# A change to a kernel

A Trainium2 kernel in raw Bass. Each change is traced through the code before it is run; then its result is given, and at the end why.

## The inputs

From the reference program:

~~~python
D_MODEL = 1024
BATCH = 1
SEQ = 512
DEPTH = 2
CHUNK = 64
HEAD_DIM = 64
NORM_EPS = 1e-6
D_RWKV = D_MODEL // 2
N_RWKV_HEADS = D_RWKV // HEAD_DIM
D_CONV = D_MODEL // 2
CONV_WIDTH = 31
LORA_DECAY = 64
LORA_ICLR = 64
LORA_GATE = 128
GN_EPS = 1e-5 * HEAD_DIM
CONV_LN_EPS = 1e-5
COLS_RWKV = 3 * D_RWKV + LORA_DECAY + LORA_ICLR + LORA_GATE
COLS_A = COLS_RWKV + 2 * D_CONV
N_FOX_HEADS = D_MODEL // HEAD_DIM
D_FOX = N_FOX_HEADS * HEAD_DIM
COLS_C = 4 * D_FOX + N_FOX_HEADS
Q_BLOCK = 128
D_FF = 2816
N_A_LAYERS = (DEPTH + 1) // 2
N_C_LAYERS = DEPTH // 2
GRID_W = 64
ROPE_THETA = 10000.0
EPS = 1e-6
MLA_HEADS = 6
MLA_NOPE = 64
MLA_ROPE = 32
MLA_V = 64
MLA_Q_RANK = 256
MLA_KV_RANK = 128
GQA_HEADS = 6
GQA_KV_HEADS = 2
GQA_DIM = 64
GMLP_GROUPS = 4
GMLP_DIM = 64
GMLP_CHUNK = 128
W_A = MLA_HEADS * MLA_V
W_B = GQA_HEADS * GQA_DIM
W_C = GMLP_GROUPS * GMLP_DIM
D_MIX = W_A + W_B + W_C
D_IN = 1568
MEM_TOKENS = 256
MEM_HEADS = 4
MEM_DIM = 128
CONV_W = 3
def setup_inputs(seed=0):
    out = dict(first_inputs(seed))
    for name, value in second_inputs(seed + 1).items():
        if name != "x":
            out[name + "_2"] = value
    return out
def setup_inputs(seed=0):
    import zlib
    import numpy as np
    out = dict(_drawn_inputs(seed))
    spreads = {}
    factors = {'a_lnx_g': 5.072,
     'c_q_norm_g': 7.198,
     'c_k_norm_g': 7.938,
     'mla_q_norm_2': 8.0,
     'gqa_q_norm_2': 8.0,
     'gqa_k_norm_2': 8.0,
     'gmlp_v_norm_2': 5.163,
     'gmlp_b_s_2': 5.412,
     'mem_x_norm_2': 8.0,
     'mem_kv_norm_2': 8.0,
     'ffn_conv_b_2': 8.0}
    for name, (base, spread) in spreads.items():
        noise = np.random.default_rng([zlib.crc32(name.encode()), seed]).standard_normal(out[name].shape)
        drawn = base * np.exp(spread * noise) if base else spread * noise
        out[name] = __import__('jax').numpy.asarray(drawn.astype(out[name].dtype))
    for name, factor in factors.items():
        out[name] = (out[name] * factor).astype(out[name].dtype)
    return out
~~~

## The kernel

This version passes the check below. Parts that the changes do not touch are left out, as marked.

~~~python
from contextlib import ExitStack
import numpy as np
import concourse.bass as bass
from concourse import mybir
ALU = mybir.AluOpType
ACT = mybir.ActivationFunctionType
AX = mybir.AxisListType
F32 = mybir.dt.float32
F32R = mybir.dt.float32r
P128 = 128
T = 512
TT = T // P128
# ... lines 13 to 15 left out
FT = FF // P128
# ... lines 17 to 55 left out
def build(nc, dram, out, phases, final=True):
    ctx = ExitStack()
    with ctx:
# ... lines 59 to 65 left out
        X = sb("X", [128, DT, T])
# ... lines 67 to 73 left out
        WK = sb("WK", [128, 38, T])
# ... lines 75 to 77 left out
        OMU = sb("OMU", [128, 18])
        CON = sb("CON", [128, NCON])
        ST = sb("ST", [128, 3, 64])
        AS = sb("AS", [128, 4, 8])
        NRM = sb("NRM", [128, 2, TT])
        PST = sb("PST", [128, 2, TT])
        PS = ctx.enter_context(nc.psum_tensor("PS", [128, 8, 512], F32))
# ... lines 85 to 88 left out
        def S(name):
            if name not in sems:
                sems[name] = ctx.enter_context(nc.semaphore(name))
            return sems[name]
# ... lines 93 to 97 left out
        ident, ones, blk = con("ident"), con("ones"), con("blk")
# ... lines 99 to 129 left out
        def panels(eng, where, body, start=0, count=None):
# ... lines 131 to 154 left out
        def split_hi(act, slot, half, m):
# ... lines 156 to 158 left out
            nc.scalar.activation(WHI[:, slot, :], RAW[:, slot, :], ACT.Copy).then_inc(S("w_hi"), 1)
        def split_lo(dve, slot, half, m):
            dve.wait_ge(S("w_hi"), m + 1)
            nc.vector.tensor_tensor(WLO[:, slot, :], RAW[:, slot, :], WHI[:, slot, :].bitcast(F32), ALU.subtract).then_inc(S("w_lo"), 1)
        def ahead(split, eng, p, s_):
            if isinstance(p.N, int) and p.N + s_ + 2 >= NT:
                return
            split(eng, p.nslot(s_), p.nhalf(s_) + 1, p.N + (s_ + 2))
# ... lines 167 to 169 left out
        def bank(slot, i=0):
            return PS[:, 4 * slot + i, :]
        def feature_hi(pe, p, s_, hi, ks, first, i=0, n=T, fresh=None):
# ... lines 173 to 187 left out
        def feature_piece(pe, p, s_, hi, lo, ks, first, last, i=0, n=T, fresh=None):
# ... lines 189 to 260 left out
        def token_piece(pe, p, s_, hi, lo, ks, cols, first, last, tiles=TT):
# ... lines 262 to 285 left out
        def norm_square(act, pos, k):
            wait_x(act, pos, k)
            if pos < len(plan):
                gain = input_gain(*plan[pos][:2])
                nc.scalar.activation(WK_R[:, XHI + k, :], X[:, k, :], ACT.Copy, scale=gain(k)).then_inc(S("norm_hi"), 1)
            nc.scalar.activation(SC[:, k, :], X[:, k, :], ACT.Square).then_inc(S("norm_squares"), 1)
# ... lines 292 to 320 left out
        def running(dve, name, at, squares, sq_at, d):
            if 0 < d < DT - 1:
                dve.wait_ge(S(squares), sq_at + d + 1)
                if d > 1:
                    dve.wait_ge(S(name), at + d - 1)
                nc.vector.tensor_tensor(SC[:, 0, :], SC[:, 0, :], SC[:, d, :], ALU.add).then_inc(S(name), 1)
        def early(pos):
            return pos > 0 and plan[pos - 1][0] in ("mixb", "mem", "ffnc")
        def late(pos):
            return pos < len(plan) and plan[pos][0] == "ffn" and not early(pos)
# ... lines 331 to 333 left out
        def norm_root(act, n, P0):
            act.wait_ge(S("norm_sum"), n + 1)
            nc.scalar.activation(NRM[:, 0, :], PS[:, 4 * (1 - P0 % 2) + 3, 0:T:128], ACT.Sqrt, bias=eps[:, 0:1], scale=1.0 / D).then_inc(S("norm_root"), 1)
# ... lines 337 to 342 left out
        def norm_act(act, pos, n, P0):
# ... lines 344 to 346 left out
            if not early(pos):
# ... lines 348 to 353 left out
        def norm_copy(act, n, P0):
            act.wait_ge(S("norm_spread"), n + 1)
            nc.scalar.activation(RS[:, 1, :], PS[:, 4 * (1 - P0 % 2) + 2, :], ACT.Copy).then_inc(S("norm_rs"), 1)
        early_before = [0]
        for pos in range(len(plan) + 1):
            early_before.append(early_before[-1] + early(pos))
        def norm_recip(dve, n):
            dve.wait_ge(S("norm_root"), n + 1)
            nc.vector.reciprocal(NRM[:, 1, :], NRM[:, 0, :]).then_inc(S("norm_recip"), 1)
        def norm_dve(dve, n, gain):
            for k in range(DT):
                dve.wait_ge(S("norm_hi"), DT * n + k + 1)
                nc.vector.scalar_tensor_tensor(out=H_LO[:, k, :], in0=X[:, k, :], scalar=gain(k), in1=WK_R[:, XHI + k, :].bitcast(F32),
# ... lines 367 to 386 left out
        def out_product(pe, kind, p, hi, lo, fresh, between=None):
# ... lines 388 to 411 left out
        def joint_pool(pool, pos):
# ... lines 413 to 418 left out
            else:
                pool.wait_ge(S("at_pv"), b["unit"] + 8 * TT)
# ... lines 421 to 446 left out
        def joint_act(act, pos):
            act.wait_ge(S("joint_done"), joints[pos] + 1)
            nc.scalar.activation(joint_kept, PS[:, joint_bank(pos), :], ACT.Copy).then_inc(S("joint_copied"), 1)
        def mem_pool(pool):
            pool.wait_ge(S("piece_done"), 2 * FT)
            pool.dma_start(mem_raw, dram["m_mem"]).then_inc(S("mem_loaded"), 16)
# ... lines 453 to 461 left out
        def mem_act(act, where, d):
            if d == 1:
                act.wait_ge(S("mem_loaded"), 16)
                nc.scalar.activation(mem_squares, mem_raw, ACT.Square).then_inc(S("mem_squares"), 1)
            if d == 4:
                act.wait_ge(S("mem_sum"), 1)
                nc.scalar.activation(mem_root, PS[:, mem_sum_bank(where), 0:MEM], ACT.Sqrt, bias=eps[:, 0:1], scale=1.0 / D).then_inc(S("mem_root"), 1)
        def mem_dve(dve, d):
# ... lines 470 to 475 left out
            if d == 5:
                dve.wait_ge(S("mem_root"), 1)
                nc.vector.reciprocal(mem_recip, mem_root).then_inc(S("mem_recip"), 1)
# ... lines 479 to 483 left out
        def post_pe(pe, kind, where, m, hi, lo, fresh):
# ... lines 485 to 500 left out
            else:
                for _ in range(3):
                    pe.matmul(PS[:, 4 * last.slot + 3, :], ident, con("reset"), start=True, stop=True)
# ... lines 504 to 507 left out
        def post_act(act, kind, where, m, pos, gain):
            n = len(out_pieces(kind))
            for d in range(DT):
# ... lines 511 to 517 left out
                if d < DT - 1:
                    nc.scalar.activation(F[:, d, :], bank(p.slot), ACT.Copy, scale=gain(d)).then_inc(S("panel_out"), 1)
# ... lines 520 to 523 left out
            nc.scalar.activation(PST[:, 0, :], PS[:, 4 * p.slot + 1, 0:T:128], ACT.Sqrt, bias=eps[:, 0:1], scale=1.0 / D).then_inc(S("post_root"), 1)
            nc.scalar.activation(F[:, DT - 1, :], bank(p.slot), ACT.Copy, scale=gain(DT - 1)).then_inc(S("panel_out"), 1)
        def post_dve(dve, kind, where, m):
            last = len(out_pieces(kind)) - 1
            for d in range(DT):
                p = out_panel(where, d)
                for s_ in range(last):
                    ahead(split_lo, dve, p, s_)
                running(dve, "post_running", (DT - 2) * m, "post_squares", DT * m, d - 1)
                if d < DT - 1:
                    ahead(split_lo, dve, p, last)
# ... lines 535 to 537 left out
            nc.vector.reciprocal(PST[:, 1, :], PST[:, 0, :]).then_inc(S("post_recip"), 1)
            ahead(split_lo, dve, p, last)
            dve.wait_ge(S("post_spread"), m + 1)
            def add(k):
                dve.wait_ge(S("post_scaled"), DT * m + k + 1)
                nc.vector.tensor_tensor(X[:, k, :], X[:, k, :], F[:, k, :], ALU.add).then_inc(S("x_post"), 1)
# ... lines 544 to 569 left out
        def res_dve(dve, kind, where, after):
            for d in range(DT):
                p, last = out_panel(where, d), len(out_pieces(kind)) - 1
                for s_ in range(last):
                    ahead(split_lo, dve, p, s_)
                out_done(dve, p, kind)
                nc.vector.tensor_tensor(X[:, d, :], X[:, d, :], bank(p.slot), ALU.add).then_inc(S("panel_out"), 1)
                if after:
                    running(dve, "norm_running", (DT - 2) * early_before[after[0]], "norm_squares", DT * after[1], d - 1)
                ahead(split_lo, dve, p, last)
        def parts_act(act, made, at, n, hi0):
            for k in range(n):
                made(act, k)
                nc.scalar.activation(WK_R[:, hi0 + k, :], H[:, k, :], ACT.Copy).then_inc(S("mix_hi"), 1)
        def parts_dve(dve, at, n, hi0):
            for k in range(n):
                dve.wait_ge(S("mix_hi"), at + k + 1)
# ... lines 587 to 594 left out
        def ffn_pe(pe, n, b):
            g = group(b, "ffn", 0)
            panels(pe, g, lambda p: first_tiles(pe, p, b["norm"], 2), 0, 1)
            if b["norm"] == 0:
                pe.wait_ge(S("const_loaded"), 16)
            if late(b["norm"]):
                second_tiles(pe, ffn_panel(b, 1), ffn_panel(b, 0), b["norm"])
                panels(pe, g, lambda p: two_tiles(pe, p), 2)
            else:
                panels(pe, g, lambda p: two_tiles(pe, p), 1)
        def ffn_act(act, n, b):
            apart = late(b["norm"])
            def one(p):
# ... lines 608 to 622 left out
                nc.scalar.activation(at_tile(WK_R, 8, p.e), at_tile(HID, 0, p.e), ACT.Copy).then_inc(S("hidden_hi"), 1)
            panels(act, group(b, "ffn", 0), one, 0, 2)
            panels(act, group(b, "ffn", 0), one, 2)
        def ffn_dve(dve, n, b):
            apart = late(b["norm"])
            def one(p):
                first, second = p.is_first(), isinstance(p.e, int) and p.e == 1
                gate, up = SC[:, p.slot, :], SC[:, 2 + p.slot, :]
                if not (apart and second):
                    ahead(split_lo, dve, p, 0)
                if apart and first:
                    norm_tree(dve, b["norm"])
                    ahead(split_lo, dve, p, 1)
                    norm_recip(dve, b["norm"])
                    ahead(split_lo, dve, ffn_panel(b, 1), 0)
# ... lines 638 to 641 left out
                if not (apart and first):
                    ahead(split_lo, dve, p, 1)
                dve.wait_ge(S("piece_done"), p.N + 2)
                nc.vector.tensor_tensor(up, bank(p.slot, 1), RS[:, 1, :], ALU.mult).then_inc(S("panel_out"), 1)
# ... lines 646 to 651 left out
            panels(dve, group(b, "ffn", 0), one, 0, 2)
            panels(dve, group(b, "ffn", 0), one, 2)
# ... lines 654 to 662 left out
        env = dict(nc=nc, S=S, X=X, H=H, HS=HS, SC=SC, HID=HID, WK=WK, WK_R=WK_R, SC_R=SC_R, H_LO=H_LO, HID_LO=HID_LO, XHI=XHI, RS=RS, VEC=VEC, VH=VH, OMU=OMU,
                   CON=CON, ST=ST, AS=AS, PS=PS, vec=vec, con=con, ident=ident, ones=ones, blk=blk, flat=flat,
                   panels=panels, load_pieces=load_pieces, pe_bank=pe_bank, bank=bank, eps=eps, dram=dram, group=group,
                   feature_piece=feature_piece, token_piece=token_piece, h_fresh=h_fresh, two_tiles=two_tiles,
                   first_tiles=first_tiles, first_tokens=first_tokens, norm_copy=norm_copy, NRM=NRM, RAW=RAW, WHI=WHI, WLO=WLO,
                   h_hi=h_hi, h_lo=h_lo, h_hi_t=h_hi_t, h_lo_t=h_lo_t, ahead=ahead, split_hi=split_hi, split_lo=split_lo,
# ... lines 669 to 679 left out
        def _(sp):
            sp.dma_start(VEC[:], dram["vec"]).then_inc(S("vec_loaded"), 16)
            for i in range(DT // 2):
                sp.dma_start(X[:, 2 * i:2 * i + 2, :], dram["x"][:, 2 * i:2 * i + 2, :]).then_inc(S(f"x_loaded{i}"), 16)
# ... lines 684 to 696 left out
            else:
# ... lines 698 to 700 left out
                sp.dma_start(out, X[:]).then_inc(S("stored"), 16)
# ... lines 702 to 735 left out
        def _(dve):
# ... lines 737 to 742 left out
            split_lo(dve, 0, 0, 0)
            split_lo(dve, 1, 0, 1)
# ... lines 745 to 763 left out
            if final:
                norm_recip(dve, NN)
                dve.wait_ge(S("norm_spread"), NN + 1)
                for k in range(DT):
                    nc.vector.scalar_tensor_tensor(out=H[:, k, :], in0=X[:, k, :], scalar=vec("fin", k), in1=PS[:, 4 * (1 - NP_ % 2) + 2, :],
                                                   op0=ALU.mult, op1=ALU.mult).then_inc(S("out_made"), 1)
        @block.tensor
        def _(pe):
            for pos, (kind, idx, n, b) in enumerate(plan):
# ... lines 773 to 783 left out
                fresh = "mix_hi", "mix_lo", b["mix"]
# ... lines 785 to 798 left out
    def __init__(self, P0, N0, e, P, N, half):
        self.P0, self.N0, self.e, self.P, self.N, self.half = P0, N0, e, P, N, half
        self.slot = P0 % 2
    def nslot(self, s):
        return (self.N0 + s) % 2
    def nhalf(self, s):
        return self.half + (self.N0 % 2 + s) // 2
    def is_first(self):
        return isinstance(self.e, int) and self.e == 0
class Steps:
    def __init__(self, eng, sem, at=0):
        self.eng, self.sem, self.n = eng, sem, at
    def sig(self, ins):
        ins.then_inc(self.sem, 1)
        self.n += 1
    def done(self, *instructions):
        for i in instructions:
            self.sig(i)
        self.eng.wait_ge(self.sem, self.n)
def memory_attention(env, spec):
    S, PS, AS, nc, ident = env["S"], env["PS"], env["AS"], env["nc"], env["ident"]
    heads, n = spec["heads"], spec["keys"]
    N = heads * TT
# ... lines 822 to 840 stand in the diff
            pe.wait_ge(S("at_copied"), U + 1)
            if t == 0 and h >= 2:
                pe.wait_ge(S("mix_lo"), at + h - 1)
            for b in range(n // 128):
# ... lines 845 to 894 stand in the diff
    N = pairs * TT
    def unit(u):
        return u // TT, u % TT, keys(u % TT)
    def stat(i, U, n=2, j=0):
        o = 2 * (U % 4) + j
        return AS[:, i, o:o + n]
    def score_banks(u):
        o = 2 * ((u + 1) % 2)
        return slice(o, o + 2)
    def pe(pe, U0, norm0, out0, free=None, beside=None, released=None):
        def scores(u):
            g, t, n = unit(u)
            U = U0 + u
            if u == 1 and free:
                pe.wait_ge(S("panel_out"), free)
            if u >= 2:
                pe.wait_ge(S("at_exp"), U - 1)
            products = spec["products"](g, t, n)
            for k, pair in enumerate(products):
                for i, (q, k_) in enumerate(pair):
                    mm = pe.matmul(PS[:, score_banks(u).start + i, 0:n], q, k_, start=(k == 0), stop=(k == len(products) - 1))
            mm.then_inc(S("at_scores"), 1)
        def turn(u):
            g, t, n = unit(u)
            U = U0 + u
            pe.wait_ge(S("at_norm"), norm0 + u + 1)
            if u >= 1:
                pe.wait_ge(S("at_copied"), U)
            for i in range(2):
                for b in range(n // 128):
                    mm = pe.transpose(PS[:, 4 + i, 128 * b:128 * b + 128], spec["P"](u % 4, i)[:, 128 * b:128 * b + 128], ident)
            mm.then_inc(S("at_turned"), 1)
        def pv(u):
            g, t, n = unit(u)
            U = U0 + u
            pe.wait_ge(S("at_copied"), U + 1)
            if t == 0 and g >= 2:
                pe.wait_ge(S("at_out"), out0 + TT * (g - 1))
            if t == 0 and released:
                released(g)
            for b in range(n // 128):
                for i in range(2):
                    mm = pe.matmul(PS[64 * i:64 * i + 64, 6 + g % 2, 128 * t:128 * t + 128], spec["v"](g, i, b),
                                   spec["PT"](u % 2, i)[:, 128 * b:128 * b + 128],
                                   start=(t == 0 and b == 0), stop=(t == TT - 1 and b == n // 128 - 1))
            mm.then_inc(S("at_pv"), 1)
        for u in range(N + 4):
            if u < N:
                scores(u)
            if 0 <= u - 3 < N:
                turn(u - 3)
            if 0 <= u - 4 < N:
                pv(u - 4)
            if beside:
                beside(u)
    def act(act, U0, out, beside=None):
        for u in range(N + 6):
            if 0 <= u - 3 < N:
                w = u - 3
                g, t, n = unit(w)
                act.wait_ge(S("at_turned"), U0 + w + 1)
                if w >= 2:
                    act.wait_ge(S("at_pv"), U0 + w - 1)
                nc.scalar.activation(spec["PT2"](w % 2)[:, :, 0:n], PS[:, 4:6, 0:n], ACT.Copy).then_inc(S("at_copied"), 1)
            if u < N:
                g, t, n = unit(u)
                U = U0 + u
                act.wait_ge(S("at_max"), U + 1)
                if u >= 4:
                    act.wait_ge(S("at_turned"), U - 3)
                for i in range(2):
                    e = nc.scalar.activation(spec["P"](u % 4, i)[:, 0:n], PS[:, score_banks(u).start + i, 0:n], ACT.Exp, bias=stat(1, U, 1, i),
                                             accum_out=stat(2, U, 1, i))
                e.then_inc(S("at_exp"), 1)
            if u >= 5 and (u - 5) % TT == TT - 1:
                out((u - 5) // TT)
            if beside:
                beside(u)
    def dve(dve, U0, late=None, beside=None, ready=None):
        for u in range(N + 7):
            if u < N:
                g, t, n = unit(u)
                U, banks = U0 + u, score_banks(u)
                dve.wait_ge(S("at_scores"), U + 1)
                if spec.get("causal") is not None:
                    o = PS[:, banks, n - 128:n]
                    nc.vector.tensor_tensor(o, o, spec["causal"].unsqueeze(1).to_broadcast([128, 2, 128]), ALU.add).then_inc(S("at_masked"), 1)
                    dve.wait_ge(S("at_masked"), u + 1)
                nc.vector.reduce_max(stat(1, U), PS[:, banks, 0:n], AX.X, negate=True).then_inc(S("at_max"), 1)
            if 0 <= u - 1 < N:
                w = u - 1
                g, t, n = unit(w)
                dve.wait_ge(S("at_exp"), U0 + w + 1)
                nc.vector.reciprocal(stat(3, U0 + w), stat(2, U0 + w)).then_inc(S("at_recip"), 1)
                dve.wait_ge(S("at_recip"), U0 + w + 1)
                for i in range(2):
                    p = spec["P"](w % 4, i)[:, 0:n]
                    o = nc.vector.tensor_scalar(p, p, stat(3, U0 + w, 1, i), None, ALU.mult)
                o.then_inc(S("at_norm"), 1)
            if u >= 5 and (u - 5) % TT == TT - 1:
                g = (u - 5) // TT
                dve.wait_ge(S("at_pv"), U0 + TT * (g + 1))
                if ready:
                    ready(g)
                spec["out"](g, PS[:, 6 + g % 2, :]).then_inc(S("at_out"), TT)
# ... lines 1000 to 1004 left out
    return dict(pe=pe, act=act, dve=dve, n=N)
def turning(env, name, nf, src, rows=None, banks=(7, 3)):
    S, PS, ident = env["S"], env["PS"], env["ident"]
    rows = rows or (lambda f: 128)
    T_ = 4
    def pe(pe, at):
        for f in range(nf):
            if f >= 2:
                pe.wait_ge(S(name + "_placed"), at + f - 1)
            for t in range(T_):
                mm = pe.transpose(PS[0:rows(f), banks[f % 2], 128 * t:128 * t + 128], src(f, t), ident)
            mm.then_inc(S(name + "_turned"), 1)
    def reader(eng, at, put):
        for f in range(nf):
            eng.wait_ge(S(name + "_turned"), at + f + 1)
            put(f, PS[0:rows(f), banks[f % 2], :]).then_inc(S(name + "_placed"), 1)
    return pe, reader
def make_ffnc(env):
    S, PS, HID, SC, H, vec, nc = (env[k] for k in ("S", "PS", "HID", "SC", "H", "vec", "nc"))
    bank, panels = env["bank"], env["panels"]
# ... lines 1025 to 1029 left out
    def pe(pe, idx, n, b):
        g = env["group"](b, "ffnc", 0)
        panels(pe, g, lambda p: env["first_tiles"](pe, p, b["norm"], 2), 0, 1)
        panels(pe, g, lambda p: env["two_tiles"](pe, p), 1)
    def ends_apart(eng, g, one):
        panels(eng, g, lambda p: one(p, first=True), 0, 1)
        panels(eng, g, one, 1, FT - 2)
        panels(eng, g, lambda p: one(p, last=True), FT - 1)
    def act(act, idx, n, b):
        WK_R = env["WK_R"]
        def one(p, first=False, last=False):
            e = p.e
            for part in range(2):
                if part == 1 or first:
                    env["ahead"](env["split_hi"], act, p, part)
                if part == 0 and first:
                    env["norm_copy"](act, b["norm"], b["P"])
                if part == 0:
                    act.wait_ge(S("cgate_scaled"), e + (FT * n + 1))
                else:
                    act.wait_ge(S("panel_out"), p.P + 1)
                nc.scalar.activation(SC[:, 4 * p.slot + part, :], SC[:, 4 * p.slot + 2 + part, :], ACT.Identity,
                                     bias=vec("fcb", idx * 2 * FT + part * FT + e),
                                     scale=vec("fcw", (idx * 3 + 1) * 2 * FT + part * FT + e)).then_inc(S("centre_tap"), 1)
            act.wait_ge(S("conv_step"), e * 4 + (STEPS * n + 2))
            nc.scalar.activation(SC[:, 4 * p.slot, :], SC[:, 4 * p.slot, :], ACT.Silu).then_inc(S("csilu_done"), 1)
            if not last:
                env["ahead"](env["split_hi"], act, p, 2)
            act.wait_ge(S("hidden_made"), e + (FT * b["hidden"] + 1))
            nc.scalar.activation(at_tile(WK_R, 8, e), at_tile(HID, 0, e), ACT.Copy).then_inc(S("hidden_hi"), 1)
        ends_apart(act, env["group"](b, "ffnc", 0), one)
    def dve(dve, idx, n, b):
        WK_R, HID_LO = env["WK_R"], env["HID_LO"]
        def one(p, first=False, last=False):
            e = p.e
            for part in range(2):
                if part == 1 or first:
                    env["ahead"](env["split_lo"], dve, p, part)
# ... lines 1068 to 1086 left out
            if not last:
                env["ahead"](env["split_lo"], dve, p, 2)
# ... lines 1089 to 1092 left out
    return dict(sp=sp, pe=pe, act=act, dve=dve)
def make_mem(env):
    S, PS, WK, nc, flat = (env[k] for k in ("S", "PS", "WK", "nc", "flat"))
    bank = env["bank"]
    NHM = 4
    WK_R = env["WK_R"]
    HI0 = 0
    qT = WK[:, 12:16, :]
    kT = flat(WK, 16, NHM * MEM).rearrange("p (h t) -> p h t", h=NHM)
    V = flat(WK, 18, 2 * 512).rearrange("p (b v) -> p b v", b=2)
    H_LO = env["H_LO"]
    att = memory_attention(env, dict(
        heads=NHM, keys=MEM,
        q=lambda h, t: qT[:, h, 128 * t:128 * t + 128], k=lambda h: kT[:, h, :], v=lambda h, b: V[:, b, 128 * h:128 * h + 128],
        P=lambda i: WK[:, 20 + i, :], PT=lambda i: WK[:, 24 + i, :], hi=lambda h: WK_R[:, HI0 + h, :], lo=lambda h: H_LO[:, h, :]))
    def sp(sp, idx, n, b):
        dram = env["dram"]
        load, group = env["load_pieces"], env["group"]
        load(sp, group(b, "mem", 0), lambda e, s_: dram["m_qk"][idx, e])
        load(sp, group(b, "mem", 1), lambda e, s_: dram["m_o"][idx, e])
    def pool(pool, idx, n, b):
        pool.wait_ge(S("kv_stored0"), 16 * 3)
        pool.wait_ge(S("kv_stored1"), 16 * 2)
        pool.wait_ge(S("joint_stored"), 16 * 3)
        pool.wait_ge(S("norm_squares"), DT * (b["norm"] + 1))
        pool.dma_start(flat(WK, 16, 4 * T), env["kv_dram"][idx]).then_inc(S("mem_loaded"), 16)
    def pe(pe, idx, n, b):
# ... lines 1120 to 1146 stand in the diff
    return dict(sp=sp, pool=pool, pe=pe, act=act, dve=dve, hi0=HI0)
def make_mixc(env):
    S, PS, SC, HID, WK, H, ST, vec, nc, flat = (env[k] for k in ("S", "PS", "SC", "HID", "WK", "H", "ST", "vec", "nc", "flat"))
    bank, eps, con = env["bank"], env["eps"], env["con"]
    NF = 16
    tok = lambda r, a: flat(r, a, TT * D).rearrange("p (t c) -> p t c", t=TT)
    q_tok, k_tok, v_tok, gate = tok(HID, 0), tok(HID, 8), tok(WK, 0), WK[:, 8:16, :]
    WK_R, HID_LO, SC_R, H_LO = env["WK_R"], env["HID_LO"], env["SC_R"], env["H_LO"]
    q_hi, q_lo, k_lo = WK_R[:, 16:24, :], HID_LO[:, 8:16, :], SC_R
    logf, cum, tmp = HID[:, 18, :], HID[:, 19, :], env["RS"][:, 0, :]
    cum_parts, sel = HID_LO[:, 20, :], HID_LO[:, 21, 0:64]
    HI0 = 8
    qg = ST[:, 2, 0:1]
    TURNS = [(0, 1), (2, 3), (4, 5), (6, 7), (8, 9), (10, 11, 12), (13, 14, 15), ()]
    TURN_BANKS = (2, 3, 6, 7)
    def k_hi(f):
        return WK_R[:, 24 + f, :] if f < 6 else HID_LO[:, 10 + f, :]
    def products(g, t, n):
        qs = slice(128 * t, 128 * t + 128)
        both = [(2 * g + i, slice(HD * i, HD * i + HD), 32 * i + 2 * g + i) for i in range(2)]
        return [[(q_hi[r, g, qs], k_hi(g)[r, 0:n]) for h, r, o in both],
                [(q_hi[r, g, qs], k_lo[r, g, 0:n]) for h, r, o in both],
# ... lines 1169 to 1172 left out
    def out_hi(g):
        return nc.scalar.activation(WK_R[:, HI0 + g, :], H[:, g, :], ACT.Copy)
    def out_lo(eng, g):
        return eng.tensor_tensor(H_LO[:, g, :], H[:, g, :], WK_R[:, HI0 + g, :].bitcast(F32), ALU.subtract)
    att = pair_attention(env, dict(
        pairs=NF // 2, keys=lambda t: 128 * (t + 1), products=products, causal=con("causal"),
        v=lambda g, i, b: v_tok[:, b, HD * (2 * g + i):HD * (2 * g + i) + HD],
        P=lambda j, i: HID[:, 2 * j + i, :], PT=lambda j, i: WK[:, 32 + 2 * j + i, :], PT2=lambda j: WK[:, 32 + 2 * j:34 + 2 * j, :],
# ... lines 1181 to 1190 left out
    def pe(pe, idx, n, b):
        P = b["P"]
        def one(p):
            env["pe_bank"](pe, p)
            for s_ in range(2):
                env["token_piece"](pe, p, s_, env["h_hi_t"], env["h_lo_t"], range(4 * s_, 4 * s_ + 4), 256, s_ == 0, s_ == 1)
        g = env["group"](b, "mixc", 0)
        env["panels"](pe, g, lambda p: env["first_tokens"](pe, p, b["norm"], (range(4), range(4, 8)), 256), 0, 1)
        env["panels"](pe, g, one, 1)
        def logits(p):
            env["pe_bank"](pe, p)
            env["feature_piece"](pe, p, 0, env["h_hi"], env["h_lo"], range(DT), True, True)
        env["panels"](pe, env["group"](b, "mixc", 1), logits)
        def gate_piece(p, s_):
            slot = p.nslot(s_)
            pe.wait_ge(S("w_lo"), p.N + (s_ + 1))
            for half in range(2):
                o = bank(p.slot, half)
                w = [slice(256 * b_ + 128 * half, 256 * b_ + 128 * half + 128) for b_ in range(4)]
                for b_ in range(4):
                    pe.matmul(o, env["WHI"][:, slot, w[b_]], env["h_hi"](4 * s_ + b_), start=(s_ == 0 and b_ == 0), stop=False)
                    pe.matmul(o, env["WLO"][:, slot, w[b_]], env["h_hi"](4 * s_ + b_), start=False, stop=False)
                for b_ in range(4):
                    mm = pe.matmul(o, env["WHI"][:, slot, w[b_]], env["h_lo"](4 * s_ + b_), start=False, stop=(s_ == 1 and b_ == 3))
            mm.then_inc(S("piece_done"), 1)
        for i in range(4):
            p = gate_panel(b, i)
            env["pe_bank"](pe, p)
            for s_ in range(2):
                gate_piece(p, s_)
                for f in TURNS[2 * i + s_]:
                    pe.wait_ge(S("fox_scaled"), f // DT + 1)
                    if f >= 4:
                        pe.wait_ge(S("fox_lo"), f - 3)
                    for t in range(TT):
                        src = (k_tok, q_tok)[f // DT][:, t, 128 * (f % DT):128 * (f % DT) + 128]
                        mm = pe.transpose(PS[:, TURN_BANKS[f % 4], 128 * t:128 * t + 128], src, env["ident"])
                    mm.then_inc(S("fox_turned"), 1)
        pe.wait_ge(S("fox_lo"), 2 * DT)
        pe.wait_ge(S("fox_dve"), 8)
        att["pe"](pe, b["unit"], b["pair"], b["out"], P + 17)
    def act(act, idx, n, b):
        P = b["P"]
        ahead, hi = env["ahead"], env["split_hi"]
        for i, dst in enumerate((q_tok, k_tok, v_tok)):
            def one(p):
# ... lines 1237 to 1241 left out
                for t in range(TT):
                    d = dst[:, t, bass.ds((p.e - 4 * i) * 256, 256)]
                    o = nc.scalar.activation(d, PS[:, 4 * p.slot + t, 0:256], ACT.Copy, scale=env["NRM"][:, 1, t:t + 1])
                o.then_inc(S("panel_out"), 1)
            if i != 1:
                env["panels"](act, env["group"](b, "mixc", 0), one, 4 * i, 2)
            if i == 2:
                act.wait_ge(S("fox_sums"), 2)
                nc.scalar.activation(flat_st(1), flat_st(0), ACT.Sqrt, bias=eps[:, 0:1], scale=1.0 / HD).then_inc(S("fox_root"), 1)
            if i != 1:
                env["panels"](act, env["group"](b, "mixc", 0), one, 4 * i + 2, 2)
            else:
                env["panels"](act, env["group"](b, "mixc", 0), one, 4, 4)
# ... lines 1255 to 1259 left out
        env["panels"](act, env["group"](b, "mixc", 1), lambda p: ahead(hi, act, p, 0))
# ... lines 1261 to 1263 left out
        st.done(nc.scalar.activation(tmp, tmp, ACT.Exp, scale=-1.0))
        st.sig(nc.scalar.activation(tmp, tmp, ACT.Ln, bias=eps[:, 1:2]))
        def placed(fs):
            for f in fs:
                act.wait_ge(S("fox_turned"), f + 1)
                o, scale = (k_hi(f), vec("ckg", 0)) if f < DT else (q_hi[:, f - DT, :], qg)
                nc.scalar.activation(o, PS[:, TURN_BANKS[f % 4], :], ACT.Copy, scale=scale).then_inc(S("fox_hi"), 1)
        for i in range(4):
# ... lines 1272 to 1279 left out
            if i == 0:
                act.wait_ge(S("fox_cum"), 1)
                for half in (slice(0, 32), slice(64, 96)):
                    st.sig(nc.scalar.activation(cum_parts[half], cum[0:32], ACT.Copy, scale=-1.0))
# ... lines 1284 to 1286 left out
        att["act"](act, b["unit"], out_rounded)
# ... lines 1288 to 1290 left out
    def dve(dve, idx, n, b):
# ... lines 1292 to 1295 left out
        def split(p):
            for s_ in range(2):
                env["ahead"](env["split_lo"], dve, p, s_)
        def sums(i):
            dve.wait_ge(S("fox_squares"), i + 1)
            nc.vector.reduce_sum(SCST[:, 0, 64 * i:64 * i + 64].rearrange("p (t h) -> p t h", t=TT),
                                 tok(SC, 0).rearrange("p t (h c) -> p t h c", c=HD), AX.X).then_inc(S("fox_sums"), 1)
# ... lines 1303 to 1306 left out
        env["panels"](dve, g, split, 0, 5)
        sums(0)
        env["panels"](dve, g, split, 5, 4)
        sums(1)
        env["panels"](dve, g, split, 9, 1)
        dve.wait_ge(S("fox_root"), 1)
        st.done(nc.vector.reciprocal(SCST[:, 0, :], SCST[:, 1, :]))
        scaled(1, k_tok)
        env["panels"](dve, g, split, 10, 1)
        scaled(0, q_tok)
        env["panels"](dve, g, split, 11, 1)
        logits = env["group"](b, "mixc", 1)
        env["panels"](dve, logits, lambda p: env["ahead"](env["split_lo"], dve, p, 0))
# ... lines 1320 to 1328 left out
        for i in range(4):
            p = gate_panel(b, i)
            env["ahead"](env["split_lo"], dve, p, 0)
            if i == 0:
# ... lines 1333 to 1336 left out
                for half in range(2):
                    o = env["ident"][:, 64 * half:64 * half + 64]
                    st.sig(tt(sel[:, 32 * half:32 * half + 32], o[:, 0:32], o[:, 32:64], ALU.add))
            low(TURNS[2 * i])
            env["ahead"](env["split_lo"], dve, p, 1)
# ... lines 1342 to 1351 left out
        def out_rest(g):
            dve.wait_ge(S("mix_hi"), b["mix"] + g + 1)
            out_lo(nc.vector, g).then_inc(S("mix_lo"), 1)
        att["dve"](dve, b["unit"], out_rest)
    return dict(sp=sp, pe=pe, act=act, dve=dve, hi0=HI0)
def make_mixb(env):
    S, PS, SC, HID, WK, H, RS, vec, nc, flat = (env[k] for k in ("S", "PS", "SC", "HID", "WK", "H", "RS", "vec", "nc", "flat"))
    WK_R, HID_LO, H_LO = env["WK_R"], env["HID_LO"], env["H_LO"]
    eps, con, ones, ident = env["eps"], env["con"], env["ones"], env["ident"]
# ... lines 1361 to 1371 left out
    U = WK[:, 10:12, :]
# ... lines 1373 to 1410 left out
    att = pair_attention(env, dict(
        pairs=NG, keys=lambda t: T, products=products, v=values,
        P=lambda j, i: SC[:, 2 * j + i, :], PT=lambda j, i: HID[:, 11 + 2 * j + i, :], PT2=lambda j: HID[:, 11 + 2 * j:13 + 2 * j, :],
# ... lines 1414 to 1463 left out
    def pe(pe, idx, n, b):
        P = b["P"]
# ... lines 1466 to 1471 left out
        env["panels"](pe, g, lambda p: env["first_tokens"](pe, p, b["norm"], ZK, ZP), 0, 1)
        env["panels"](pe, g, one, 1)
        def latent(f, o):
            for t in range(TT):
                src = cq[:, t, 128 * f:128 * f + 128] if f < 2 else ckv[:, t, :]
                mm = pe.transpose(PS[:, o, 128 * t:128 * t + 128], src, ident)
# ... lines 1478 to 1495 left out
        def heads(fs):
            for f in fs:
                if f >= 4:
                    pe.wait_ge(S("heads_lo"), 16 * n + f - 3)
                for t in range(TT):
                    mm = pe.transpose(PS[0:head_rows(f), head_bank(b, f), 128 * t:128 * t + 128], head_src(f, t), ident)
# ... lines 1502 to 1542 left out
        def beside(u):
# ... lines 1544 to 1546 left out
            if u == att["n"] + 1:
# ... lines 1548 to 1554 left out
        att["pe"](pe, b["unit"], b["pair"], b["out"], None, beside, released)
# ... lines 1556 to 1560 left out
    def out_pe(pe, where, n, b, hi, lo):
        first = [env["out_panel"](where, d) for d in range(2)]
        def high(j, d):
            p, k = first[d], ORDER[j]
            slot, w, o = p.nslot(0), slice(128 * k, 128 * k + 128), env["bank"](p.slot)
            pe.wait_ge(S("mix_hi"), b["mix"] + j + 1)
            pe.matmul(o, env["WHI"][:, slot, w], hi(k), start=(j == 0), stop=False)
            pe.matmul(o, env["WLO"][:, slot, w], hi(k), start=False, stop=False)
        def low(j, d):
            p, k = first[d], ORDER[j]
            pe.wait_ge(S("mix_lo"), b["mix"] + j + 1)
# ... lines 1572 to 1592 left out
    def act(act, idx, n, b):
        P = b["P"]
        A, B = halves(b)
        ahead, hi = env["ahead"], env["split_hi"]
        copy = lambda o, x, scale=1.0: nc.scalar.activation(o, x, ACT.Copy, scale=scale)
# ... lines 1598 to 1603 left out
        def root(a, z, m):
            nc.scalar.activation(MST[:, 1, a:z], MST[:, 0, a:z], ACT.Sqrt, bias=eps[:, 0:1], scale=1.0 / m).then_inc(S("hyb_roots"), 1)
# ... lines 1606 to 1656 left out
        for f in range(16):
            if f == 10:
                act.wait_ge(S("gmlp_y"), 2 * (n + 1))
                for k in range(2):
                    nc.scalar.activation(GSQ[:, k, :], U[:, k, :], ACT.Square).then_inc(S("gmlp_squares"), 1)
# ... lines 1662 to 1667 left out
        def squared(g):
            act.wait_ge(*((S("at_out"), b["out"] + TT * (g + 1)) if g < NG - 1 else (S("at_pv"), b["unit"] + TT * NG)))
# ... lines 1670 to 1684 left out
    def dve(dve, idx, n, b):
# ... lines 1686 to 1688 left out
        ahead, rest = env["ahead"], env["split_lo"]
        r = MST[:, 0, :]
        def total(d, s):
            nc.vector.reduce_sum(d, s, AX.X).then_inc(S("hyb_sums"), 1)
# ... lines 1693 to 1707 left out
        pair = lambda x: x.rearrange("p t h (n two) -> p t h n two", two=2)
# ... lines 1709 to 1762 left out
        for f in range(16):
            if f == 6:
# ... lines 1765 to 1771 left out
                for gp in range(2):
                    tt(U[:, gp, :], U[:, gp, :], mixed[gp], ALU.mult).then_inc(S("gmlp_y"), 1)
# ... lines 1774 to 1778 left out
        nc.vector.reciprocal(MST[:, 0, 0:4], MST[:, 1, 0:4]).then_inc(S("gmlp_recip"), 1)
        def beside(u):
# ... lines 1781 to 1788 left out
            if u == 4:
                for j, k in enumerate((6, 7)):
                    dve.wait_ge(S("mix_hi"), b["mix"] + j + 1)
# ... lines 1792 to 1797 left out
        nc.vector.reciprocal(MST[:, 0, 44:52], MST[:, 1, 44:52]).then_inc(S("hyb_o_recip"), 1)
        dve.wait_ge(S("at_out"), b["out"] + att["n"])
        for j in range(7):
# ... lines 1801 to 1805 left out
            if j >= 1:
                k = ORDER[1 + j]
                dve.wait_ge(S("mix_hi"), b["mix"] + j + 2)
                tt(H_LO[:, k, :], H[:, k, :], WK_R[:, HI0 + k, :].bitcast(F32), ALU.subtract).then_inc(S("mix_lo"), 1)
    return dict(sp=sp, pool=pool, pe=pe, act=act, dve=dve, hi0=HI0, out_pe=out_pe)
def make_mixa(env):
    S, PS, SC, HID, WK, H, RS, ST, vec, nc, flat = (env[k] for k in ("S", "PS", "SC", "HID", "WK", "H", "RS", "ST", "vec", "nc", "flat"))
    eps, con, ones, blk, ident, bank, OMU = (env[k] for k in ("eps", "con", "ones", "blk", "ident", "bank", "OMU"))
# ... lines 1814 to 1864 left out
    for at, count in FILL.items():
# ... lines 1866 to 1899 left out
    def pool(pool, idx, n, b):
# ... lines 1901 to 1909 left out
        pool.dma_start(flat(HID, 8, DT * MEM), env["memn_dram"][0]).then_inc(S("mem_loaded"), 16)
        for g in range(5):
            if g == 2:
                pool.wait_ge(S("inverse"), 1)
                pool.wait_ge(S("wy_done"), 4)
                pool.dma_start(flat(HID, 16, DT * MEM), env["memn_dram"][1]).then_inc(S("mem_loaded"), 16)
# ... lines 1916 to 1922 left out
    def pe(pe, idx, n, b):
        P = b["P"]
# ... lines 1925 to 1947 left out
        def kv_unit(u):
# ... lines 1949 to 1952 left out
            if u % 64 == 0:
                pe.wait_ge(S("mem_loaded"), 32 + 16 * l)
# ... lines 1955 to 2148 left out
    def act(act, idx, n, b):
        P = b["P"]
# ... lines 2151 to 2161 left out
        for i, e in enumerate(ORDER):
# ... lines 2163 to 2182 left out
            if i in (AT[21] + 1, AT[21] + 2):
                act.wait_ge(S("glu_made"), 2)
                for f in (2 * (i - AT[21]) - 2, 2 * (i - AT[21]) - 1):
                    act.wait_ge(S("decay_sums"), 2 * f + 2)
                    sc.activation(e_in(f), cum[:, f, :], ACT.Exp, scale=-DECAY).then_inc(S("decays"), 1)
                    sc.activation(e_inv[:, f, :], cum[:, f, :], ACT.Exp, scale=DECAY).then_inc(S("decays"), 1)
                    sc.activation(sg[:, f, :], sg[:, f, :], ACT.Exp, scale=-DECAY).then_inc(S("decays"), 1)
            if i == AT[21] + 3:
                act.wait_ge(S("decays"), 12)
                for a in range(2):
                    sc.activation(ends[:, 2 * a:2 * a + 2, :], E_IN[:, a, 0:2, C - 1:T:C], ACT.Copy).then_inc(S("decays"), 1)
            if e < 14:
                act.wait_ge(S("proj_scaled"), shifts + 1)
                sc.activation(HID[:, e, :], SC[:, p.slot, :], ACT.Copy, scale=OMU[:, e:e + 1]).then_inc(S("shift_base"), 1)
# ... lines 2197 to 2200 left out
        def keep(*at):
            for g in groups_ended(at):
# ... lines 2203 to 2207 left out
                sc.activation(kept[g % 2], PS[:, KVB, :], ACT.Copy).then_inc(S("kv_copied"), 1)
# ... lines 2209 to 2219 left out
        for q in range(TT):
            act.wait_ge(S("wy_done"), q + 1)
            sc.activation(NV[:, q, :], PS[:, NVB[q], :], ACT.Copy).then_inc(S("wy_copied"), 1)
            keep("n", q)
        for q in range(TT):
            for half in range(2):
                act.wait_ge(S("wy_done"), 5 + 2 * q + half)
                both = WK[:, 17 + q:26 + q:8, 256 * half:256 * half + 256].rearrange("p w (h c) -> p h w c", c=64)
                sc.activation(both, PS[:, WZB[2 * q + half], :].rearrange("p (h w c) -> p h w c", w=2, c=64), ACT.Copy).then_inc(S("wy_copied"), 1)
            keep("wz", q)
        for half in range(2):
            for k, (dst, banks) in enumerate(((F2, FB), (E2, EB))):
# ... lines 2232 to 2234 left out
                for j in range(4):
                    o = dst[half].rearrange("p c h v -> p c (h v)")[:, j:8:4, :]
                    sc.activation(o, PS[:, banks[half][j], :].rearrange("p (c v) -> p c v", c=2), ACT.Copy).then_inc(S("ef_copied"), 1)
# ... lines 2238 to 2246 left out
        for f in range(4):
            sc.activation(y[:, f, :], PS[:, TB[f], :], ACT.Copy).then_inc(S("y_copied"), 1)
# ... lines 2249 to 2251 left out
        for f in range(4):
            act.wait_ge(S("gn_sums"), 4 + f + 1)
            sc.activation(sums[:, 8 * f:8 * f + 8], PS[:, TB[f], 0:T:64], ACT.Sqrt, bias=eps[:, 2:3], scale=1.0 / HD).then_inc(S("head_roots"), 1)
# ... lines 2255 to 2259 left out
        sc.activation(sums[:, 0:TT], PS[:, TB[1], 0:T:128], ACT.Sqrt, bias=eps[:, 3:4], scale=1.0 / 512).then_inc(S("head_roots"), 1)
        for f in range(4):
            act.wait_ge(S("ln_normed"), f + 1)
            sc.activation(H[:, 4 + f, :], acc[:, f, :], ACT.Silu, scale=vec("cln_g", f), bias=vec("cln_b", f)).then_inc(S("conv_out"), 1)
# ... lines 2264 to 2268 left out
    def dve(dve, idx, n, b):
        P = b["P"]
# ... lines 2271 to 2282 left out
        def kk_recip():
            dve.wait_ge(S("head_roots"), 1)
            ve.reciprocal(recips, sums).then_inc(S("head_recips"), 1)
# ... lines 2286 to 2421 left out
        ve.reciprocal(recips, sums).then_inc(S("head_recips"), 1)
# ... lines 2423 to 2426 left out
        for f in range(4):
            if f == 3:
                dve.wait_ge(S("head_roots"), 6)
                ve.reciprocal(recips[:, 0:TT], sums[:, 0:TT]).then_inc(S("head_recips"), 1)
# ... lines 2431 to 2438 left out
    return dict(sp=sp, pool=pool, pe=pe, act=act, dve=dve, hi0=HI0)
def makers():
    return dict(ffnc=make_ffnc, mem=make_mem, mixc=make_mixc, mixb=make_mixb, mixa=make_mixa)
# ... lines 2442 to 2529 left out
def kernel(**inputs):
# ... lines 2531 to 2534 left out
    dram = {n[3:]: nc.dram_tensor(n, a.shape, mybir.dt.from_np(a.dtype), kind="ExternalInput").ap()
# ... lines 2536 to 2543 left out
~~~

## The check

Each version is built for the chip and then run in the instruction-level simulator with its race detector on. The run must end, and the outputs must be finite and agree with the reference within bounds. A version can fail by a data race, a semaphore race, a deadlock, NaN or inf, wrong values, a read of memory that it has not written, or a refusal by the build. The simulator fills memory that was never written with NaN and refuses most reads of bytes that still belong to an earlier tile.

## Change 1, to the kernel above

~~~diff
--- before.py
+++ after.py
@@ -822,19 +822,40 @@
     P, PT = spec["P"], spec["PT"]
     def stat(i, U):
         return AS[:, i, U % 8:U % 8 + 1]
-    def pe(pe, U0, norm0, at):
-        def scores(u):
-            U = U0 + u
-            if u >= 3:
-                pe.wait_ge(S("at_exp"), U - 2)
-            pe.matmul(PS[:, u % 3, 0:n], spec["q"](u // TT, u % TT), spec["k"](u // TT), start=True, stop=True).then_inc(S("at_scores"), 1)
+    EARLY = 3
+    def scores(pe, U0, u):
+        U = U0 + u
+        if u >= 3:
+            pe.wait_ge(S("at_exp"), U - 2)
+        pe.matmul(PS[:, 1 + u % 3, 0:n], spec["q"](u // TT, u % TT), spec["k"](u // TT), start=True, stop=True).then_inc(S("at_scores"), 1)
+    def exponential(act, U0, u):
+        U = U0 + u
+        act.wait_ge(S("at_max"), U + 1)
+        if u >= 4:
+            act.wait_ge(S("at_turned"), U - 3)
+        nc.scalar.activation(P(u % 4)[:, 0:n], PS[:, 1 + u % 3, 0:n], ACT.Exp, bias=stat(1, U),
+                             accum_out=stat(2, U)).then_inc(S("at_exp"), 1)
+    def top(dve, U0, u):
+        U = U0 + u
+        dve.wait_ge(S("at_scores"), U + 1)
+        nc.vector.reduce_max(stat(1, U), PS[:, 1 + u % 3, 0:n], AX.X, negate=True).then_inc(S("at_max"), 1)
+    def normalised(dve, U0, w):
+        dve.wait_ge(S("at_exp"), U0 + w + 1)
+        nc.vector.reciprocal(stat(3, U0 + w), stat(2, U0 + w)).then_inc(S("at_recip"), 1)
+        dve.wait_ge(S("at_recip"), U0 + w + 1)
+        p = P(w % 4)[:, 0:n]
+        nc.vector.tensor_scalar(p, p, stat(3, U0 + w), None, ALU.mult).then_inc(S("at_norm"), 1)
+    def pe(pe, U0, norm0, at, projected):
+        turn_banks = (7, 4 * ((projected + 1) % 2))
         def turn(u):
             U = U0 + u
             pe.wait_ge(S("at_norm"), norm0 + u + 1)
+            if u == 1:
+                pe.wait_ge(S("panel_out"), projected - 1)
             if u >= 2:
                 pe.wait_ge(S("at_copied"), U - 1)
             for b in range(n // 128):
-                mm = pe.transpose(PS[:, 3 + u % 2, 128 * b:128 * b + 128], P(u % 4)[:, 128 * b:128 * b + 128], ident)
+                mm = pe.transpose(PS[:, turn_banks[u % 2], 128 * b:128 * b + 128], P(u % 4)[:, 128 * b:128 * b + 128], ident)
             mm.then_inc(S("at_turned"), 1)
         def pv(u):
             h, t, U = u // TT, u % TT, U0 + u
@@ -845,50 +866,41 @@
                 mm = pe.matmul(PS[:, 5 + h % 2, 128 * t:128 * t + 128], spec["v"](h, b), PT(u % 3)[:, 128 * b:128 * b + 128],
                                start=(t == 0 and b == 0), stop=(t == TT - 1 and b == n // 128 - 1))
             mm.then_inc(S("at_pv"), 1)
-        for u in range(N + 4):
+        for u in range(EARLY, N + 4):
+            if u == N - TT:
+                pe.wait_ge(S("panel_out"), projected)
             if u < N:
-                scores(u)
+                scores(pe, U0, u)
             if 0 <= u - 3 < N:
                 turn(u - 3)
             if 0 <= u - 4 < N:
                 pv(u - 4)
-    def act(act, U0):
-        for u in range(N + 6):
+    def act(act, U0, projected):
+        turn_banks = (7, 4 * ((projected + 1) % 2))
+        for u in range(EARLY, N + 6):
             if 0 <= u - 3 < N:
                 w = u - 3
                 act.wait_ge(S("at_turned"), U0 + w + 1)
                 if w >= 3:
                     act.wait_ge(S("at_pv"), U0 + w - 2)
-                nc.scalar.activation(PT(w % 3)[:, 0:n], PS[:, 3 + w % 2, 0:n], ACT.Copy).then_inc(S("at_copied"), 1)
+                nc.scalar.activation(PT(w % 3)[:, 0:n], PS[:, turn_banks[w % 2], 0:n], ACT.Copy).then_inc(S("at_copied"), 1)
             if u < N:
-                U = U0 + u
-                act.wait_ge(S("at_max"), U + 1)
-                if u >= 4:
-                    act.wait_ge(S("at_turned"), U - 3)
-                nc.scalar.activation(P(u % 4)[:, 0:n], PS[:, u % 3, 0:n], ACT.Exp, bias=stat(1, U),
-                                     accum_out=stat(2, U)).then_inc(S("at_exp"), 1)
+                exponential(act, U0, u)
             if u >= 5 and (u - 5) % TT == TT - 1:
                 h = (u - 5) // TT
                 act.wait_ge(S("at_pv"), U0 + TT * (h + 1))
                 nc.scalar.activation(spec["hi"](h), PS[:, 5 + h % 2, :], ACT.Copy).then_inc(S("mix_hi"), 1)
     def dve(dve, U0, at):
-        for u in range(N + 6):
+        for u in range(EARLY, N + 6):
             if u < N:
-                U = U0 + u
-                dve.wait_ge(S("at_scores"), U + 1)
-                nc.vector.reduce_max(stat(1, U), PS[:, u % 3, 0:n], AX.X, negate=True).then_inc(S("at_max"), 1)
-            if 0 <= u - 1 < N:
-                w = u - 1
-                dve.wait_ge(S("at_exp"), U0 + w + 1)
-                nc.vector.reciprocal(stat(3, U0 + w), stat(2, U0 + w)).then_inc(S("at_recip"), 1)
-                dve.wait_ge(S("at_recip"), U0 + w + 1)
-                p = P(w % 4)[:, 0:n]
-                nc.vector.tensor_scalar(p, p, stat(3, U0 + w), None, ALU.mult).then_inc(S("at_norm"), 1)
+                top(dve, U0, u)
+            if EARLY <= u - 1 < N:
+                normalised(dve, U0, u - 1)
             if u >= 5 and (u - 5) % TT == TT - 1:
                 h = (u - 5) // TT
                 dve.wait_ge(S("mix_hi"), at + h + 1)
                 nc.vector.tensor_tensor(spec["lo"](h), PS[:, 5 + h % 2, :], spec["hi"](h).bitcast(F32), ALU.subtract).then_inc(S("mix_lo"), 1)
-    return dict(pe=pe, act=act, dve=dve, n=N)
+    return dict(pe=pe, act=act, dve=dve, n=N, early=range(EARLY), scores=scores, exponential=exponential, top=top, normalised=normalised)
 def pair_attention(env, spec):
     S, PS, AS, nc, ident = env["S"], env["PS"], env["AS"], env["nc"], env["ident"]
     pairs, keys = spec["pairs"], spec["keys"]
@@ -1120,27 +1132,40 @@
         qk = env["group"](b, "mem", 0)
         def q_one(p):
             env["pe_bank"](pe, p)
+            if p.e == 3:
+                pe.wait_ge(S("mem_loaded"), 64 + 16 * n)
+                for u in att["early"]:
+                    att["scores"](pe, b["unit"], u)
             env["feature_piece"](pe, p, 0, env["h_hi"], env["h_lo"], range(DT), True, True)
         env["panels"](pe, qk, lambda p: env["first_tiles"](pe, p, b["norm"], 1), 0, 1)
         env["panels"](pe, qk, q_one, 1, 3)
-        pe.wait_ge(S("panel_out"), b["P"] + 4)
-        pe.wait_ge(S("mem_loaded"), 64 + 16 * n)
-        att["pe"](pe, b["unit"], b["pair"], b["mix"])
+        att["pe"](pe, b["unit"], b["pair"], b["mix"], b["P"] + 4)
     def act(act, idx, n, b):
         ahead, hi, qk = env["ahead"], env["split_hi"], env["group"](b, "mem", 0)
         env["panels"](act, qk, lambda p: ahead(hi, act, p, 0), 0, 1)
         env["norm_copy"](act, b["norm"], b["P"])
-        env["panels"](act, qk, lambda p: ahead(hi, act, p, 0), 1, 3)
-        att["act"](act, b["unit"])
+        env["panels"](act, qk, lambda p: ahead(hi, act, p, 0), 1, 2)
+        for u in att["early"]:
+            att["exponential"](act, b["unit"], u)
+        env["panels"](act, qk, lambda p: ahead(hi, act, p, 0), 3, 1)
+        att["act"](act, b["unit"], b["P"] + 4)
     def dve(dve, idx, n, b):
         qk = env["group"](b, "mem", 0)
         def q_one(p):
-            env["ahead"](env["split_lo"], dve, p, 0)
+            if p.e < 3:
+                env["ahead"](env["split_lo"], dve, p, 0)
+            else:
+                for u in att["early"]:
+                    att["top"](dve, b["unit"], u)
+                for u in att["early"]:
+                    att["normalised"](dve, b["unit"], u)
             if p.is_first():
                 dve.wait_ge(S("norm_rs"), b["norm"] + 1)
             dve.wait_ge(S("piece_done"), p.N + 1)
             nc.vector.scalar_tensor_tensor(out=at_tile(WK, 12, p.e), in0=bank(p.slot), scalar=128 ** -0.5, in1=env["RS"][:, 1, :],
                                            op0=ALU.mult, op1=ALU.mult).then_inc(S("panel_out"), 1)
+            if p.e == 3:
+                env["ahead"](env["split_lo"], dve, p, 0)
         env["panels"](dve, qk, q_one, 0, 1)
         env["panels"](dve, qk, q_one, 1, 3)
         att["dve"](dve, b["unit"], b["mix"])
~~~

### Trace

1. The diff, in order.
   - Scores, exp and max move to helpers. Score banks change from `u % 3` (0..2) to `1 + u % 3` (1..3). `EARLY = 3`.
   - `turn` now writes `turn_banks = (7, 4 * ((projected + 1) % 2))` instead of 3 and 4. At u == 1 it gains a wait for `panel_out` of `projected - 1`.
   - The PE, ACT and DVE attention loops start at 3. PE waits for `panel_out` of `projected` at u = N - TT.
   - ACT copies from `turn_banks`.
   - `make_mem` pe issues scores 0..2 before panel 3's product. The full waits on `panel_out` `b["P"] + 4` and `mem_loaded` before attention go; the second moves up.
   - `make_mem` act and dve run the early exp, max and normalise around panel 3. The DVE weight split of panel 3 moves after its read.

2. Shapes. heads = 4 and TT = 4 give N = 16, with n = 256. One score tile is 1 KiB of fp32 per partition, inside a 2 KiB bank. The q projection has four panels, e = 0..3, in bank `4 * p.slot`. `slot = P0 % 2`, and the other code waits `p.P + 1` for panel `p.P`. So panel e leaves `panel_out` at b["P"] + e + 1, and projected = b["P"] + 4 is reached only after panel 3 is read.

3. Early scores. Can q or k be unwritten? `pe_bank` precedes panel 3, whose body is left out. Panel 1 shares panel 3's slot, so reuse of that bank requires panel 1's read, `panel_out` b["P"] + 2. That implies head 0 of q, written by panel 0. Tiles 0..2 all belong to head 0, since 0//4 = 1//4 = 2//4 = 0. k lies in WK 16..17, and `pe.wait_ge(S("mem_loaded"), 64 + 16 * n)` now stands before these scores. This closes except for the unseen text of `pe_bank`.

4. Do score banks 1..3 meet the norm's banks? `norm_copy` reads bank `4 * (1 - P0 % 2) + 2`, which can be 2. DVE's first panel waits for `norm_rs` before raising `panel_out`, so the early scores at e == 3 come after it. The root's bank +3 is read earlier still, before the recip and spread. No overlap with the projection, which uses 0 and 4.

5. Early loop, is there a cycle? PE scores 0..2 wait on no exp (u < 3). DVE tops 0..2 wait on scores 1..3 of the unit, ACT exps wait on those tops, and the normalise steps wait on the exps. ACT does panel 2's split before the exps, which needs nothing of panel 3. Panel 3's product needs weight piece N of panel 3, split by panel 1's `ahead` (`p.N + 2`). Nothing here waits on panel 3's read. No cycle.

6. P tiles are WK 20..22, written while panel 3 may still read `h_hi`. Where is XHI? Its line is left out. `mixc` writes WK 0..8, the gate at 8..16 and q_hi/k_hi at 16..29 between gate products that read `h_hi`, which leaves 30..37 if WK_R views WK. Nothing printed puts XHI on 20..23.

7. Semaphore continuity. The early part raises `at_scores`, `at_max`, `at_exp`, `at_recip` and `at_norm` by 3 each, in the same unit order. The loops resume at u = 3: `scores(3)` waits for `at_exp` U0 + 1, top(3) for `at_scores` U0 + 4, and DVE's `EARLY <= u - 1` first normalises w = 3 at u = 4. No unit is skipped or repeated.

8. q for later heads. scores(4) reads head 1, panel 1. scores(8) reads head 2, panel 2: turn(1), at u = 4, has already waited for `projected - 1`, i.e. panel 2. scores(12) reads head 3 after the wait at u = 12 for `projected`. The q reads close.

9. Turn banks. With b["P"] even, say 0: projected = 4 and the odd turn bank is 4 * (5 % 2) = 4. Panels 0..3 sit in banks 0, 4, 0, 4, so bank 4 is panel 3's. With b["P"] odd, say 1: projected = 5, the turn bank is 0, and panels sit in 4, 0, 4, 0. Again it is panel 3's. The base slot agrees with `norm_copy`, which places the norm in the half opposite to `P0 % 2`.

10. Does turn(1) wait for panel 3's read? Its waits are `at_norm` of norm0 + 2 and `panel_out` of `projected - 1`, which is b["P"] + 3. That count is reached when panel 2 has been read, from the other slot's bank. Panel 3's read raises it to b["P"] + 4.

11. Could another wait supply the order? PE between panel 3's product and turn(1): scores(3) waits `at_exp` U0 + 1; turn(0) waits `at_norm` norm0 + 1; scores(4) waits `at_exp` U0 + 2. All come from the early steps. DVE at e == 3 runs normalised(0), (1), (2), and only then waits for `piece_done` and issues `scalar_tensor_tensor(... in0=bank(p.slot) ...)`. `at_norm` norm0 + 2 is therefore raised before that read is issued. The wait for `projected` comes at u = 12, eight turns too late. Nothing orders the read before the transposes.

12. Consequence: PE writes columns 0..255 of panel 3's bank while, or before, VectorE reads its 512 columns, over the same 128 partitions. The Trainium skill's PSUM page states that a TensorE write and a VectorE read of one bank and quadrant at once is a collision, and that guarding must be by bank. Overwriting first would also leave head 3's q wrong.

13. The remaining places. turn(0) uses bank 7, clear of scores 1..3 and pv banks 5 and 6. turn(3) waits for `at_copied` U0 + 2, so reuse among turns closes. The output projection's reuse of the turn bank follows pv(15), which waits for the copy of unit 15. The moved split on DVE at e == 3 prepares an output weight piece, needed only later.

14. Forecast: no hang and no unwritten read stands in the way. The first fault met is the unordered pair on panel 3's bank, DVE's projection read against PE's turn(1), present whatever the parity of b["P"]. Wrong head 3 values are only the possible sequel, so a data race is expected.

Verdict before the run: it fails with a data race (chance of passing: 5 in 100).

### Result

The version failed with a data race.

~~~text
PsumBankConflict: PSUM bank conflict (core 0): DVE READ(PS) and the earlier PE WRITE(PS) both use PSUM bank 4, partitions 0-31, and nothing orders them: the earlier instruction is PE instruction #12995 and engine DVE is only synchronized with PE instructions through #12989.
Prior Instruction I-19433 :  PE Matmult out=[dt.float32@PS_set+2176:[[4096, 128], [1, 128]]] in=[dt.float32@CON_set:[[1536, 128], [1, 128]], dt.float32@WK_set+10880:[[19456, 128], [1, 128]]] start_tensor_calc=True stop_tensor_calc=True is_transpose=True tile_size=(128, 128) tile_position=(0, 0)  update:S[at_turned]++1
Current Instruction I-7908 : DVE TensorScalarPtr wait:S[piece_done]>=369 out=[dt.float32@WK_set+7680:[[19456, 128], [1, 512]]] in=[dt.float32@PS_set+2048:[[4096, 128], [1, 512]], 0.08838834764831845, dt.float32@RS_set+512:[[1024, 128], [1, 512]]] op0=AluOpType.mult reverse0=False op1=AluOpType.mult reverse1=False apply_transpose=False is_tensor_scalar_addr=False is_scalar_tensor_tensor=True is_tensor_tensor_scan=False negate_second_output=False  update:S[panel_out]++1
~~~

## Trying a fix

Steps 10 and 11 found it. `PS_set+2176` is bank 4, column 128, and `WK_set+10880` is `P(1)`, so PE #12995 belongs to `turn(1)`. The DVE read of `PS_set+2048` writes `WK_set+7680`, head 3. The wait must count `projected`, including that read.

~~~diff
--- before.py
+++ after.py
@@ -852,5 +852,5 @@
             pe.wait_ge(S("at_norm"), norm0 + u + 1)
             if u == 1:
-                pe.wait_ge(S("panel_out"), projected - 1)
+                pe.wait_ge(S("panel_out"), projected)
             if u >= 2:
                 pe.wait_ge(S("at_copied"), U - 1)
~~~

The wait now includes the read of panel 3, so every odd turn follows it, for either parity. No cycle appears: that read needs the three early units and panel 3's product, all issued earlier on PE. The wait at `u == N - TT` becomes redundant. The remaining risk is a later conflict hidden by this stop, around the output projection or left-out `pe_bank`; the printed waits suggest none. Chance of passing: 90 in 100.

The patched version passed the check.

The run confirms that the wait for `projected` orders panel 3's read before every odd turn; the patched version was not run on a chip. This cures the fault and keeps the early units and the banks. It gives up the overlap of `turn(1)` and the PE work behind it with that read. The wait at `u == N - TT` is now redundant; no run tested its removal.

## Why change 1 failed

The deciding rule is in the Trainium skill's PSUM page: accesses of two engines to one bank and quadrant must be ordered. Before the change, the wait for `panel_out` of `b["P"] + 4` stood ahead of all attention and covered every projection read. On a chip the unordered pair could raise a collision and return wrong data, or overwrite columns 0..255 of head 3's q projection before DVE reads them; not run.

The trace in hindsight. The forecast was right. Steps 9 to 11 decided it, and they hold: the odd turn bank is panel 3's, the wait covers only panel 2, and `at_norm` precedes the read.

Step 3 rested partly on the left-out body of `pe_bank`, and step 6 on the unprinted value of `XHI`. The patched version keeps both arrangements and passed, which settles them for the checker only. Step 12's wrong head 3 values would be a sequel of the same race, which the patched version lacks.

To carry over. When a blanket wait before a phase is replaced by a smaller count, work out which panels' reads that count certifies, and check that every earlier read of the PSUM bank reused behind it is among them or is ordered by another wait.
